# A change to a kernel

A Trainium2 kernel in raw Bass. Each change is traced through the code before it is run; then its result is given, and at the end why.

## The inputs

From the reference program:

~~~python
D_MODEL = 1024
BATCH = 1
SEQ = 128
DEPTH = 1
DEC_BATCH = 1
DEC_SEQ = 512
PAST_LEN = 128
GRID_W = 64
HEAD_DIM = 64
N_Q_HEADS = 8
N_KV_HEADS = 2
GQA_GROUP = N_Q_HEADS // N_KV_HEADS
D_ATTN = N_Q_HEADS * HEAD_DIM
D_KV = N_KV_HEADS * HEAD_DIM
RWKV_HEAD = 64
N_RWKV_HEADS = 8
D_RWKV = N_RWKV_HEADS * RWKV_HEAD
DECAY_LORA = 32
AAA_LORA = 32
GATE_LORA = 96
D_RWKV_IN = 3 * D_RWKV + 2 * DECAY_LORA + 2 * AAA_LORA + GATE_LORA
D_IN = D_ATTN + 2 * D_KV + D_RWKV_IN
D_MIX = D_ATTN + D_RWKV
RWKV_SPLITS = [D_RWKV, 2 * D_RWKV, 3 * D_RWKV, 3 * D_RWKV + 2 * DECAY_LORA, 3 * D_RWKV + 2 * DECAY_LORA + 2 * AAA_LORA]
N_GROUPS = 4
EXPERTS_PER_GROUP = 4
N_EXPERTS = N_GROUPS * EXPERTS_PER_GROUP
TOP_K_FINE = 2
D_EXPERT = 512
Q_BLOCK = 128
ROPE_THETA = 10000.0
NORM_EPS = 1e-6
GN_EPS = 64e-5
DECAY_SCALE = 0.6065306597
kernel_name = 'hymba_gqa_rwkv7_hmoe_diffusion_step'
~~~

The reference program's inputs, by name, type and shape:

~~~text
x_prompt: float32 [1, 128, 1024]
x_sample: float32 [1, 512, 1024]
cache_k: float32 [1, 1, 128, 2, 64]
cache_v: float32 [1, 1, 128, 2, 64]
state_rwkv: float32 [1, 1, 2, 8, 64, 64]
c: float32 [1, 1024]
c_ctx: float32 [1024]
w_mod: float32 [1, 1024, 6144]
b_mod: float32 [1, 6144]
norm1_g: float32 [1, 1024]
norm2_g: float32 [1, 1024]
w_in: float32 [1, 1024, 2528]
mu_shift: float32 [1, 2, 1760]
q_norm_g: float32 [1, 64]
k_norm_g: float32 [1, 64]
w0: float32 [1, 2, 512]
w_lora_up: float32 [1, 2, 32, 512]
a0: float32 [1, 2, 512]
a_lora_up: float32 [1, 2, 32, 512]
g_lora_up: float32 [1, 96, 512]
k_k: float32 [1, 512]
k_a: float32 [1, 512]
r_k: float32 [1, 8, 64]
ln_x_g: float32 [1, 512]
ln_x_b: float32 [1, 512]
w_out: float32 [1, 1024, 1024]
router_c: float32 [1, 1024, 4]
router_c_b: float32 [1, 4]
router_f: float32 [1, 1024, 16]
router_f_b: float32 [1, 16]
exp_gate: float32 [1, 16, 1024, 512]
exp_up: float32 [1, 16, 1024, 512]
exp_down: float32 [1, 16, 512, 1024]
~~~

## The kernel

This version passes the check below. Parts that the changes do not touch are left out, as marked.

~~~python
from contextlib import ExitStack
import numpy as np
import concourse.bass as bass
from concourse import mybir
F32 = mybir.dt.float32
I32 = mybir.dt.int32
ACT = mybir.ActivationFunctionType
ALU = mybir.AluOpType
AX = mybir.AxisListType
P = 128
D = 1024
KT = D // P
T_CTX, T_LAT = 128, 512
T = T_CTX + T_LAT
NTT = T // P
HD = 64
NQ, NKV = 8, 2
D_ATTN = NQ * HD
D_KV = NKV * HD
D_QKV = D_ATTN + 2 * D_KV
PAST = 128
D_RWKV = 512
NC4 = D_RWKV // P
LORA_IN = 128
GATE_LORA = 96
NET = 14
C = 64
NCH = T // C
# ... lines 29 to 32 left out
CAPQ = (4, 3, 5, 2, 2, 4, 2, 2, 4, 3, 3, 3, 3, 4, 2, 2)
# ... lines 34 to 43 left out
_CONST = {}
def _const_cols():
    at = 0
# ... lines 47 to 51 left out
        _CONST[name] = (at, n)
# ... lines 53 to 113 left out
        self.eng, self.sem, self.n = eng, sem, 0
# ... lines 115 to 118 left out
def build(nc, x_prompt, x_sample, cache_k, cache_v, state_rwkv, c, c_ctx, w_mod, b_mod, norm1_g, norm2_g, w_in,
# ... lines 120 to 123 left out
    with ctx:
        phase_sems = []
        def sem(name):
            one = nc.alloc_semaphore(name)
            phase_sems.append(one)
            return one
        top = [0]
        arena = ctx.enter_context(nc.sbuf_tensor("arena", [P, 53000], F32))
        ps = ctx.enter_context(nc.psum_tensor("ps", [P, 8, 512], F32))
        def view(at, *shape):
            n = int(np.prod(shape))
            assert at + n <= 53000, (at, n)
            v = arena[:, at:at + n]
            if len(shape) == 1:
                return v
            names = "abcdef"[:len(shape)]
            return v.rearrange("p (%s) -> p %s" % (" ".join(names), " ".join(names)), **dict(zip(names, shape)))
# ... lines 141 to 156 left out
        rope_c, rope_s = cst("rope_c", 4, HD), cst("rope_s", 4, HD)
# ... lines 158 to 161 left out
        a0v = take(2, NC4)
        kkv, kav, ka1v, rkv, lngv, lnbv = (take(NC4) for _ in range(6))
        gq, gk = take(HD), take(HD)
        LORA_AT = top[0]
        lora_w = take(D_RWKV)
        take(D_RWKV)
        lora_a = take(D_RWKV)
# ... lines 169 to 178 left out
        vcache = take(P)
# ... lines 180 to 183 left out
        CB = top[0]
        rws = view(CB, NET, T)
        qk = view(CB + NET * T, NTT, D_ATTN + D_KV)
        vv = view(CB + NET * T + NTT * (D_ATTN + D_KV), NTT, D_KV)
        R = CB + NET * T + NTT * D_QKV
        attn_d = nc.dram_tensor("attn_scratch", (P, NC4 * T), F32, kind="Internal").ap()
        bonus_d = nc.dram_tensor("bonus_scratch", (P, NC4 * T), F32, kind="Internal").ap()
# ... lines 191 to 194 left out
        at = R
# ... lines 196 to 229 left out
        def chunk_of(what):
# ... lines 231 to 234 left out
            lo, hi = ((0, 512), (512, 768))[j] if kind == "qkv" else (768 + 512 * j, min(768 + 512 * (j + 1), 2528))
# ... lines 236 to 246 left out
        mod_cp, mod2_mm, mod2_cp, red_mm, row_ok, row_tmp = (sem(n) for n in (
# ... lines 248 to 257 left out
        qkv_mm, q_ok, kv_ok, rw_mm, raw_ok, shift_ok = (sem(n) for n in ("qkv_mm", "q_ok", "kv_ok", "rw_mm", "raw_ok", "shift_ok"))
        st_cv, raw_zero = sem("st_cv"), sem("raw_zero")
        dve1, act1, pool1 = sem("dve1"), sem("act1"), sem("pool1")
        at = max(at, MIX_SUMS_END)
# ... lines 262 to 265 left out
        lw_in = view(CB + NET * T + NCH * NC4 * C, T)
        ksq = view(R + NTT * D + 640, NC4, T)
        rk40 = view(LORA_AT + 3 * D_RWKV, P)
        ksq_ok, n_mm, n_ok, nstd_ok, rec_ok, tanh_ok, ones_row = (sem(n) for n in (
            "ksq_ok", "n_mm", "n_ok", "nstd_ok", "rec_ok", "tanh_ok", "ones_row"))
        qT, kT = view(R, 4, T), view(R + 4 * T, T + PAST)
        rot1, rot2 = [htmp.rearrange("p a n -> p (a n)")[:, 640 * i:640 * i + 640] for i in range(2)]
        qn = view(R + NTT * D, NTT, 640)
        sq = qn
        hss, hrs = view(R + NTT * D + 3200, NTT, 10), view(R + NTT * D + 3250, NTT, 10)
        sq_ok, hss_ok, hstd_ok, qn_ok, kc_out, tq_mm, tq_ok = (sem(n) for n in (
            "sq_ok", "hss_ok", "hstd_ok", "qn_ok", "kc_out", "tq_mm", "tq_ok"))
        assert at <= 53000, at
# ... lines 279 to 285 stand in the diff
            (mu[:, 0, 0:13], col(mu_shift[0, 0, 0:13 * P])), (mu[:, 1, 0:13], col(mu_shift[0, 1, 0:13 * P])),
            (mu[0:96, 0, 13:14], mu_shift[0, 0, 13 * P:].rearrange("(p a) -> p a", a=1)),
            (mu[0:96, 1, 13:14], mu_shift[0, 1, 13 * P:].rearrange("(p a) -> p a", a=1)),
        ]
        small = [
            (kkv, col(k_k[0])), (kav, col(k_a[0])), (rkv, col(r_k[0].rearrange("h k -> (h k)"))),
# ... lines 292 to 301 left out
        for z in range(2):
            small += [(a0v[:, z, :], col(a0[0, z]))]
        def decay_logits(pe, tt):
            if tt == 0:
                pe.wait_ge(tanh_ok, 3)
                pe.wait_ge(ones_row, 2)
            if tt >= 2:
                pe.wait_ge(sigw_ok, 2 * tt - 2)
            for z in range(2):
                r_ = slice(64 * z, 64 * z + 33)
                pe.matmul(ps[:, 4 + 2 * (tt % 2) + z, :], lw_in[r_, tt * P:(tt + 1) * P], lora_w[r_, :], start=True, stop=True).then_inc(wl_mm, 1)
# ... lines 313 to 318 stand in the diff
                for tt in range(NTT):
                    src_x = x_prompt[0] if tt == 0 else x_sample[0, (tt - 1) * P:tt * P, :]
                    sp.dma_start(xs[:, tt, :], src_x).then_inc(ld_x[tt], 16)
                for n, (what, slot) in enumerate(order1):
                    src, w = chunk_of(what)
                    if held_by[what]:
# ... lines 325 to 327 left out
                        elif kind == "qkv":
# ... lines 329 to 377 left out
            def _(act):
# ... lines 379 to 402 left out
                def low_out(n):
                    m, e = width_of(E_ORDER[n]), E_ORDER[n]
                    act.wait_ge(rw_mm, n + 1)
                    for cc, (raw_at, t0, bank, w) in enumerate(((1, 0, 2 + n, T_CTX), (130, T_CTX, n, T_LAT))):
                        act.activation(raw[0:m, n, raw_at:raw_at + w], ps[0:m, bank, 0:w], ACT.Identity, bias=low_c[0:m, n, cc:cc + 1])
                        ins = act.activation(rws[0:m, e, t0:t0 + w], ps[0:m, bank, 0:w], ACT.Identity, bias=low_m[0:m, n, cc:cc + 1],
                                             scale=mu_c0[0:m, e:e + 1])
# ... lines 410 to 437 left out
                def qk_turned(tt):
                    act.wait_ge(tq_mm, tt + 1)
                    if tt == 0:
                        act.activation(kT[:, T:T + PAST], ps[:, 6, P:2 * P], ACT.Copy)
                    act.activation(kT[:, tt * P:(tt + 1) * P], ps[:, 6, 0:P], ACT.Copy)
                    act.activation(qT[:, :, tt * P:(tt + 1) * P], ps[:, 7, :].rearrange("p (j t) -> p j t", t=P),
                                   ACT.Copy).then_inc(tq_ok, 1)
# ... lines 445 to 450 stand in the diff
                    act.activation(raw[0:m, u, 1:129], ps[0:m, 2 + u, 0:T_CTX], ACT.Copy)
                    act.activation(raw[0:m, u, 130:642], ps[0:m, u, :], ACT.Copy)
                    act.activation(rws[0:m, e, 0:T_CTX], ps[0:m, 2 + u, 0:T_CTX], ACT.Copy, scale=mu_c0[0:m, e:e + 1])
                    act.activation(rws[0:m, e, T_CTX:], ps[0:m, u, :], ACT.Copy, scale=mu_c0[0:m, e:e + 1]).then_inc(raw_ok, 1)
                    if n - N_LOW < NTT:
                        qk_turned(n - N_LOW)
                    if n in COPY_AT:
                        g = COPY_AT[n]
                        act.wait_ge(mod2_mm, 4 * g + 4)
                        act.activation(modrow[:, g, :], ps[:, 4 + g, :], ACT.Copy).then_inc(mod2_cp, 1)
                    if n == 7:
                        act.wait_ge(qn_ok, NTT)
                        act.wait_ge(shift_ok, 2)
                        act.activation(gate_in[0:GATE_LORA, :], gate_in[0:GATE_LORA, :], ACT.Sigmoid)
                        for z in range(2):
                            act.activation(lw_in[64 * z:64 * z + 32, :], lora_in[32 * z:32 * z + 32, :], ACT.Tanh).then_inc(tanh_ok, 1)
                        act.wait_ge(tanh_ok, 2)
                        act.activation(lora_in[0:64, :], lora_in[64:128, :], ACT.Copy).then_inc(tanh_ok, 1)
                    if n == 10:
                        act.wait_ge(shift_ok, 10)
                        act.wait_ge(tq_mm, NTT)
                        for c4 in range(NC4):
                            act.activation(ksq[:, c4, :], rws[:, 4 + c4, :], ACT.Square, scale=kkv[:, c4:c4 + 1]).then_inc(ksq_ok, 1)
# ... lines 474 to 483 stand in the diff
                def scaled(tt):
                    one = slice(tt, tt + 1)
                    dve.wait_ge(act1, tt + 1)
                    dve.tensor_scalar(ssq[:, one], ssq[:, one], 1.0 / D, EPS, ALU.mult, ALU.add).then_inc(var_ok, 1)
# ... lines 488 to 533 left out
                def mixed(n):
                    e = E_ORDER[n]
                    m = width_of(e)
                    dve.wait_ge(raw_ok, n + 1)
                    r_, o = raw[0:m, n % 2, :], rws[0:m, e, :]
                    for k, off in ((0, 0), (1, 2)):
                        for (a, b), base in (((0, T_CTX), 0), ((T_CTX, T), T_CTX + 1)):
                            ins = dve.scalar_tensor_tensor(o[:, a:b], r_[:, base + off:base + off + b - a],
                                                           mu[0:m, k, e:e + 1], o[:, a:b], ALU.mult, ALU.add)
                            if k == 1 and a:
                                ins.then_inc(shift_ok, 1)
                            else:
                                ch(ins)
# ... lines 547 to 586 left out
                def turned_heads(tt):
                    x = qn[:, tt, :]
                    xh = x.rearrange("p (h d) -> p h d", d=HD)
                    q_out = x[:, 0:512].rearrange("p (j g d) -> p g j d", g=2, d=HD)
                    r1 = rot1.rearrange("p (h d) -> p h d", d=HD)
                    ch(dve.tensor_tensor(r1, qk[:, tt, :].rearrange("p (h d) -> p h d", d=HD),
                                         hrs[:, tt, :].unsqueeze(2).to_broadcast([P, 10, HD]), ALU.mult))
                    if tt == 0:
                        for g in range(2):
                            dve.tensor_tensor(q_out[:, g], r1[:, 4 * g:4 * g + 4], gq.unsqueeze(1).to_broadcast([P, 4, HD]), ALU.mult)
                        dve.tensor_tensor(xh[:, 8:10], r1[:, 8:10], gk.unsqueeze(1).to_broadcast([P, 2, HD]), ALU.mult).then_inc(qn_ok, 1)
                        dve.wait_ge(qn_ok, 1)
                        return
                    dve.tensor_tensor(xh[:, 0:8], r1[:, 0:8], gq.unsqueeze(1).to_broadcast([P, 8, HD]), ALU.mult)
                    ch(dve.tensor_tensor(xh[:, 8:10], r1[:, 8:10], gk.unsqueeze(1).to_broadcast([P, 2, HD]), ALU.mult))
                    cosb = rope_c[:, tt - 1, :].unsqueeze(1).to_broadcast([P, 10, HD])
                    dve.tensor_tensor(r1, xh, cosb, ALU.mult)
                    x4 = x.rearrange("p (h a d) -> p h a d", a=4, d=16)
                    o4 = rot2.rearrange("p (h a d) -> p h a d", a=4, d=16)
                    s4 = rope_s[:, tt - 1, :].rearrange("p (a d) -> p a d", a=4)
                    for k in range(4):
                        ins = dve.tensor_tensor(o4[:, :, k, :], x4[:, :, k ^ 1, :],
                                                s4[:, k, :].unsqueeze(1).to_broadcast([P, 10, 16]), ALU.mult)
                    ch(ins)
                    r2 = rot2.rearrange("p (h d) -> p h d", d=HD)
                    for g in range(2):
                        dve.tensor_tensor(q_out[:, g], r1[:, 4 * g:4 * g + 4], r2[:, 4 * g:4 * g + 4], ALU.add)
                    dve.tensor_tensor(xh[:, 8:10], r1[:, 8:10], r2[:, 8:10], ALU.add).then_inc(qn_ok, 1)
# ... lines 615 to 631 stand in the diff
                        if g == 0:
                            dve.tensor_tensor(row, ps[0:8, 6, :], brow2[0:8, g, :], ALU.add).then_inc(row_ok, 1)
                        else:
                            dve.wait_ge(ld_g2, 32)
                            dve.scalar_tensor_tensor(row, ps[0:8, 6, :], gain_rows[0:8, :], brow2[0:8, g, :], ALU.add, ALU.add).then_inc(row_tmp, 1)
                            dve.wait_ge(row_tmp, 1)
                            dve.tensor_tensor(row, row, g2row[0:8, :], ALU.mult).then_inc(row_ok, 1)
# ... lines 639 to 644 stand in the diff
                    pe.wait_ge(ld_ring[slot_of(what)], landed(what))
                    for k in range(KT):
                        g = k % 4
                        mm = pe.matmul(ps[32 * g:32 * g + 32, bank, :], cond32[:, k, 3 - row:35 - row], ring_of(what)[:, k, :],
# ... lines 649 to 729 left out
                def reduce_rows(g):
                    pe.wait_ge(mod2_cp, g + 1)
                    pe.wait_ge(ld_const2, 16)
                    if g:
                        pe.wait_ge(row_ok, g)
                    else:
                        pe.wait_ge(tq_ok, NTT)
                    pe.matmul(ps[0:8, 6, :], eye32[:, 0:8], modrow[:, g, :], start=True, stop=True).then_inc(red_mm, 1)
                def mod2(J):
                    four_columns(4 + J // 4, ("mod2", J), J % 4, J % 4 == 0, J % 4 == 3).then_inc(mod2_mm, 1)
                def turn_values(tt):
                    if tt >= 2:
                        pe.wait_ge(vt_ok, tt - 1)
# ... lines 743 to 748 stand in the diff
                    pe.wait_ge(ksq_ok, NC4)
                    for tt in range(NTT):
                        for c4 in range(NC4):
                            mm = pe.matmul(ps[32 * c4:32 * c4 + 32, 7, 0:P], nsel[:, 8 - 2 * tt:40 - 2 * tt], ksq[:, c4, tt * P:(tt + 1) * P],
                                           start=(tt == 0), stop=(tt == NTT - 1))
                    mm.then_inc(n_mm, 1)
# ... lines 755 to 767 left out
                for n, e in list(enumerate(E_ORDER))[N_LOW:]:
# ... lines 769 to 771 left out
                    u = n % 2
                    pe.wait_ge(raw_ok, n - 1)
                    for lo, hi, b in ((T_CTX, T, u), (0, T_CTX, 2 + u)):
# ... lines 775 to 892 stand in the diff
                for e in ZERO_LATE:
                    zero_region(sp, e, zrow)
                sp.dma_start(xg_d[SPARE_ROW:, :].rearrange("p (h n) -> p h n", n=512), zrow.unsqueeze(1).to_broadcast([P, 2, 512])).then_inc(z_done, 16)
                sp.dma_start(yg_d[STORED * P:, :].rearrange("(p b) (h n) -> p (b h) n", p=P, n=512),
                             zrow.unsqueeze(1).to_broadcast([P, 4, 512])).then_inc(z_done, 16)
                sp.wait_ge(z_done, 16 * (NE + 2))
            @block.gpsimd
            def _(pool):
                for u in range(2):
                    pool.wait_ge(st_row[u], 32)
                pool.memset(zrow, 0.0).then_inc(z_again, 1)
                pool.wait_ge(kkb_mm, NC4)
                pool.dma_start(mask_s.rearrange("p z a n -> p (z a n)"), consts[:, NCONST:NCONST + 8 * C]).then_inc(ld_mask, 16)
                pool.wait_ge(ld_mask, 16)
            @block.tensor
            def _(pe):
                def bonus_sums(c4):
# ... lines 910 to 922 stand in the diff
                        mm = pe.matmul(ps[:, tt // 4, (tt % 4) * P:(tt % 4 + 1) * P], bsel[32 * c4:32 * c4 + 32, tt],
# ... lines 924 to 943 stand in the diff
                        pe.wait_ge(siga_ok, 2 * NC4)
                    else:
                        pe.wait_ge(exps_ok, 2 * n + p)
                    for i, tt in enumerate(ROUND[p]):
                        mm = pe.matmul(ps[:, 7, i * P:(i + 1) * P], sigT[:, z, tt, c4 * P:(c4 + 1) * P], upto[:, z], start=True, stop=True)
                    mm.then_inc(cs_mm, 1)
                def scores(i):
                    L, j = PAIRS2[i]
# ... lines 952 to 958 stand in the diff
                    for g in range(2):
                        pe.matmul(ps[:, 2 * g + 1, 0:PAST], group(qT, g)[:, j, tok], group(kT, g)[:, T:T + PAST],
                                  start=True, stop=True).then_inc(s_mm, 1)
                def ctx_scores(g):
                    if g == 0:
                        pe.wait_ge(exps_ok, 4 * NC4)
                    else:
                        pe.wait_ge(cexp_ok, 4)
                    for j in range(4):
                        mm = pe.matmul(ps[:, 7, j * P:(j + 1) * P], group(qT, g)[:, j, 0:P], group(kT, g)[:, 0:P], start=True, stop=True)
                    mm.then_inc(xs_mm, 1)
                def turn(i, g):
                    n = 2 * i + g
                    pe.wait_ge(exp_ok, n + 1)
                    if n:
                        pe.wait_ge(pt_ok, n)
                    else:
                        pe.wait_ge(siga_ok, 2 * NC4)
# ... lines 977 to 979 left out
                    if k >= 0:
                        pe.wait_ge(inv_ok, k + 1)
                        for y in range(2):
                            mm = pe.matmul(ps[64 * y:64 * y + 64, 5, P:2 * P], rinv[:, 2 * k + y:2 * k + y + 1].to_broadcast([P, HD]), ident,
                                           start=True, stop=True)
                    mm.then_inc(pt_mm, 1)
                def values(i):
                    L, j = PAIRS2[i]
                    pe.wait_ge(pt_ok, 2 * i + 2)
                    if i:
                        pe.wait_ge(ev_ok, i)
                    for y in range(5):
                        for g in range(2):
# ... lines 993 to 1009 stand in the diff
                for i in range(NP2):
                    turn(i, 0)
                    if i + 1 < NP2:
                        scores(i + 1)
                    turn(i, 1)
                    if i == NP2 - 1:
                        pe.wait_ge(ops_done, 2 * NC4)
                        pe.wait_ge(exp_ok, 2 * NP2)
                        for n in range(4):
                            diag_blocks(pe, n, (n - n % 2, n - n % 2 + 1), n % 2).then_inc(first_mm, 1)
                    if i < NP2 - 2:
# ... lines 1021 to 1025 left out
                pe.wait_ge(cnorm_ok, 1)
                pe.wait_ge(pt_ok, 2 * NP2)
# ... lines 1028 to 1030 left out
                mm.then_inc(ct_mm, 1)
                values(NP2 - 1)
                pe.wait_ge(ct_ok, 1)
                for g in range(2):
                    mm = pe.matmul(ps[64 * g:64 * g + 64, 7, :], vv[:, 0, HD * g:HD * g + HD], probT_c[:, g].rearrange("p j t -> p (j t)"),
                                   start=True, stop=True)
                mm.then_inc(cpv_mm, 1)
            @block.scalar
            def _(act):
                def decays(k):
                    act.wait_ge(wl_mm, k + 1)
                    act.activation(sigT[:, k % 2, k // 2, :], ps[:, 4 + k % 4, :], ACT.Sigmoid).then_inc(sigw_ok, 1)
                def rates(c4):
# ... lines 1044 to 1050 stand in the diff
                        act.activation(part(z, K_, c4), part(z, B_, c4), ACT.Identity, bias=ka1v[:, c4:c4 + 1],
                                       scale=kav[:, c4:c4 + 1]).then_inc(kf_ok, 1)
                def exps(n, p):
                    c4, z = n // 2, 1 - n % 2
                    act.wait_ge(cs_mm, 2 * n + p + 1)
                    if n >= 2 and p == 0:
                        act.wait_ge(ops_done, n - 1)
                    last = C - 1 if z == 0 else 0
                    lo, hi = 2 * ROUND[p][0], 2 * ROUND[p][-1] + 2
                    sums = ps[:, 7, 0:(hi - lo) * C].rearrange("p (c t) -> p c t", t=C)
                    act.activation(part(z, R_, c4)[:, lo:hi], sums, ACT.Exp, scale=-DS)
                    act.activation(pc_all[:, z, c4, lo:hi], sums[:, :, last], ACT.Exp, scale=-DS)
                    act.activation(by_chunk(t_ei[n % 2])[:, lo:hi], sums, ACT.Exp, scale=DS).then_inc(exps_ok, 1)
                def ctx_exps(g):
                    act.wait_ge(cmax_ok, g + 1)
                    for j in range(4):
                        m = 32 + 4 * g + j
                        act.activation(prob_c[:, g, j], ps[:, 7, j * P:(j + 1) * P], ACT.Exp, bias=negmax[:, m:m + 1],
                                       accum_out=rsum[:, m:m + 1]).then_inc(cexp_ok, 1)
# ... lines 1070 to 1097 left out
                for i in range(NP2):
# ... lines 1099 to 1110 left out
                    if i in (5, 9, 13):
                        act.wait_ge(ev_ok, i - 1)
                        attn_store(i // 4, i // 4 - 1)
                for n in range(0, 4, 2):
                    act.wait_ge(first_mm, n + 2)
                    diag_out(act, Mx, slice(n, n + 2), n).then_inc(first_out, 1)
                ctx_exps(1)
                act.wait_ge(ct_mm, 1)
                act.activation(probT_c.rearrange("p g j t -> p g (j t)"), ps[:, 4:6, :], ACT.Copy).then_inc(ct_ok, 1)
                act.wait_ge(ev_ok, NP2)
                attn_store(NLAT, NLAT - 1)
                act.wait_ge(cpv_mm, 1)
                act.wait_ge(st_aT[0], 32)
                act.activation(attnT[0], ps[:, 7, :].rearrange("p (j t) -> p j t", t=P), ACT.Copy).then_inc(at_ok, 1)
                act.wait_ge(at_ok, 1)
                attn_store(0, NLAT)
                act.wait_ge(st_bo, 16)
                act.wait_ge(st_aT[0], 32)
                act.wait_ge(st_aT[1], 16)
# ... lines 1130 to 1139 stand in the diff
                    dve.wait_ge(bo_mm, c4 + 1)
                    v_ = halves(rws[:, 8 + c4, :])
                    dve.tensor_tensor(v_, two_banks(2), v_, ALU.mult).then_inc(bo_ok, 1)
                def unit_keys(c4):
                    dve.wait_ge(kkb_mm, c4 + 1)
                    dve.scalar_tensor_tensor(part(0, A_, c4), by_chunk(rws[:, 4 + c4, :]), kkv[:, c4:c4 + 1], by_chunk(whole(0)), ALU.mult, ALU.mult).then_inc(kk_ok, 1)
                def product(n, k):
                    c4, z = n // 2, 1 - n % 2
                    kk, ei = part(0, A_, c4), by_chunk(t_ei[n % 2])
                    R__, B__, K__, A__ = (part(z, i, c4) for i in (R_, B_, K_, A_))
                    if k == 0:
                        dve.wait_ge(siga_ok, 2 * c4 + 2)
                        dve.wait_ge(kf_ok, 2 * c4 + 2)
                        dve.tensor_tensor(B__, B__, kk, ALU.mult).then_inc(bk_ok, 1)
                    elif k == 1:
                        dve.tensor_tensor(K__, K__, by_chunk(rws[:, 4 + c4, :]), ALU.mult).then_inc(bk_ok, 1)
                    elif k == 2:
                        dve.wait_ge(exps_ok, 2 * n + 2)
                        dve.wait_ge(bk_ok, 2 * n + 1)
                        if n:
                            dve.wait_ge(ops_done, n)
                        k3, e3, a3 = kk, R__, A__
                        if z:
                            dve.tensor_copy(a3[:, :, C - 1:C], k3[:, :, C - 1:C])
                            dve.tensor_tensor(a3[:, :, 0:C - 1], k3[:, :, 0:C - 1], e3[:, :, 1:C], ALU.mult).then_inc(a_ok, 1)
# ... lines 1165 to 1171 left out
                    else:
                        dve.wait_ge(a_ok, n + 1)
                        dve.tensor_tensor(R__, R__, by_chunk(rws[:, c4, :]), ALU.mult).then_inc(ops_done, 1)
                def maximum(i, g):
                    n = 2 * i + g
                    dve.wait_ge(s_mm, n + 1)
                    dve.tensor_reduce(negmax[:, n:n + 1], score_banks(g), AX.X, ALU.max, negate=True).then_inc(max_ok, 1)
                def ctx_maximum(g):
                    dve.wait_ge(xs_mm, g + 1)
                    dve.tensor_reduce(negmax[:, 32 + 4 * g:36 + 4 * g], ps[:, 7, :].rearrange("p (j t) -> p j t", t=P), AX.X, ALU.max,
                                      negate=True).then_inc(cmax_ok, 1)
                def inverted(i):
                    dve.wait_ge(exp_ok, 2 * i + 2)
                    dve.reciprocal(rinv[:, 2 * i:2 * i + 2], rsum[:, 2 * i:2 * i + 2]).then_inc(inv_ok, 1)
                def divided(i):
                    L, j = PAIRS2[i]
                    if j == 0 and L >= 2:
                        dve.wait_ge(st_aT[L % 2], 16 * (L // 2))
# ... lines 1190 to 1201 stand in the diff
                maximum(0, 1)
                for i in range(NP2):
                    product(i // 2, 3 * (i % 2))
                    inverted(i)
                    if i >= 2:
                        divided(i - 2)
                    if i + 1 < NP2:
# ... lines 1209 to 1214 left out
                dve.wait_ge(ops_done, 2 * NC4)
# ... lines 1216 to 1218 left out
                dve.wait_ge(first_out, 2)
# ... lines 1220 to 1316 left out
        with nc.Block() as block:
            @block.sync
            def _(sp):
                assert steps_until(1, 0, 2) <= 2 and steps_until(0, 0, 4) <= 4
                assert steps_until(1, 7, NCH) <= 6 and steps_until(1, 4, 7) <= 8
                for s in range(2, STEPS):
# ... lines 1323 to 1326 left out
                    for k, done in enumerate((d1_mm, l5_mm, d2_mm)):
# ... lines 1328 to 1336 left out
                        else:
# ... lines 1338 to 1340 left out
                            to, src, got = (bonus2, bonus_d, ld_bo) if s < 8 else (attnX, attn_d, ld_at)
# ... lines 1342 to 1371 left out
            def _(pe):
# ... lines 1373 to 1383 left out
                def inner(s):
# ... lines 1385 to 1388 left out
                    for p in range(2):
                        for j in range(NC4):
                            h = p * NC4 + j
                            for z in range(2):
                                X = (T1 if z == 0 else T2)[g % 2]
# ... lines 1394 to 1704 left out
        for n in range(NE):
            at, to = sum(CAPQ[:n]), sum(CAPQ[:n + 1])
            FIRST_ROUND.append(at // 4)
            LAST_ROUND.append((to - 1) // 4)
            for r in range(at // 4, (to - 1) // 4 + 1):
                lo, hi = max(at, 4 * r), min(to, 4 * r + 4)
# ... lines 1711 to 1730 left out
        prod = small_view(NTT, NE)
# ... lines 1732 to 2653 left out
~~~

## The check

Each version is built for the chip and then run in the instruction-level simulator with its race detector on. The run must end, and the outputs must be finite and agree with the reference within bounds. A version can fail by a data race, a semaphore race, a deadlock, NaN or inf, wrong values, a read of memory that it has not written, or a refusal by the build. The simulator fills memory that was never written with NaN and refuses most reads of bytes that still belong to an earlier tile.

## Change 1, to the kernel above

~~~diff
--- before.py
+++ after.py
@@ -279,7 +279,8 @@
         vt = view(CB + NET * T, NTT, 2, NC4, C)
         vt_mm, vt_ok, wl_mm = sem("vt_mm"), sem("vt_ok"), sem("wl_mm")
         COPY_AT = {9: 0, 12: 1}
-        ROW_AT = {10: 0, 13: 1}
+        ROW_AHEAD = {11: 0, 13: 1}
+        VALUES_BESIDE = {3: (0, 1), 5: (2, 3), 7: (4,)}
         def col(v):
             return v.rearrange("(t p) -> p t", p=P)
         small_mu = [
@@ -313,6 +314,106 @@
         N_LOW = 2
         def width_of(e):
             return P if e < NET - 1 else GATE_LORA
+        CHM = R + 4 * T + T + PAST
+        chm = view(CHM, 2, NCH, NC4, 4, C)
+        at = CHM + 8 * NC4 * T
+        sigT = view(at, 2, NTT, D_RWKV)
+        prob_c, probT_c = view(at, 2, 4, P), view(at + 8 * P, 2, 4, P); at += 2 * NTT * D_RWKV
+        probT = view(at, 2, 2, 6, P); at += 2 * 2 * 6 * P
+        t_ei = [view(at, T), lw_in]; at += T
+        t_rk = [t_ei[0], probT.rearrange("p a g y t -> p (a g y t)")[:, 0:T]]
+        negmax, rsum, rinv = view(at, 40), view(at + 40, 40), view(at + 80, 40); at += 120
+        zrow = view(53000 - 512, 512)
+        assert at <= 53000 - 512, at
+        attnT = [view(_CONST["rope_c"][0], 4, P), rws[:, 12, 0:4 * P].rearrange("p (j t) -> p j t", t=P)]
+        prob = view(LORA_AT, 2, 640)
+        A_, R_, B_, K_ = range(4)
+        def side_of(z, j):
+            return z ^ (j % 2)
+        def place_of(z, k, j):
+            return 5 - k if side_of(z, j) and k >= B_ else k
+        z_again = sem("zrow_set")
+        (rk_ok, bo_mm, bo_ok, kkb_mm, kk_ok, sigw_ok,
+         al_mm, siga_ok, kf_ok, cs_mm, exps_ok, bk_ok, a_ok, ops_done, st_bo) = (sem(n) for n in (
+             "rk_ok", "bo_mm", "bo_ok", "kkb_mm", "kk_ok", "sigw_ok", "al_mm", "siga_ok", "kf_ok", "cs_mm", "exps_ok", "bk_ok", "a_ok", "ops_done", "st_bo"))
+        (xs_mm, cmax_ok, cexp_ok, cnorm_ok, ct_mm, ct_ok, cpv_mm, s_mm, max_ok, exp_ok, inv_ok, pt_mm, pt_ok, pv_mm, ev_ok, at_ok,
+         dve2) = (sem(n) for n in (
+             "ctx_s_mm", "ctx_max_ok", "ctx_exp_ok", "ctx_norm_ok", "ctx_turn_mm", "ctx_turn_ok", "ctx_pv_mm", "s_mm", "max_ok",
+             "exp_ok", "inv_ok", "pt_mm", "pt_ok", "pv_mm", "ev_ok", "at_ok", "dve2"))
+        st_aT, st_last = [sem("st_attn0"), sem("st_attn1")], nc.alloc_semaphore("st_attn_last")
+        NLAT = NTT - 1
+        PAIRS2 = [(L, j) for L in range(NLAT) for j in range(4)]
+        NP2 = len(PAIRS2)
+        def group(v, g):
+            return v[64 * g:64 * g + 64]
+        def value_tile(y, g):
+            return vv[:, 1 + y, HD * g:HD * g + HD] if y < 4 else vcache[:, HD * g:HD * g + HD]
+        def score_banks(g):
+            return ps[:, 2 * g:2 * g + 2, :].rearrange("p b n -> p (b n)")[:, 0:640]
+        def two_banks(b, m=P):
+            return ps[0:m, b:b + 2, 0:T // 2]
+        def rate_bank(z):
+            return 4 + 2 * z
+        def whole(b, n=T):
+            return ps[:, b:b + 2, :].rearrange("p b n -> p (b n)")[:, 0:n]
+        def divisors_with(i, g):
+            return NP2 - 1 if (i, g) == (NP2 - 1, 1) else i - 1 if g == 0 else -1
+        def divisors(i):
+            return probT[:, (i + 1) % 2, 0, 5] if i + 1 < NP2 else probT[:, i % 2, 1, 5]
+        def halves(v):
+            return v.rearrange("p (b n) -> p b n", b=2)
+        def by_chunk(v):
+            return v.rearrange("p (c t) -> p c t", t=C)
+        def part(z, k, c4):
+            return chm[:, z, :, c4, place_of(z, k, c4), :]
+        N_CTX = T_CTX // C
+        STEPS = NCH
+        NHEAD = 2 * NC4
+        def chunk_at(z, s):
+            f, n = (0, N_CTX) if s < N_CTX else (N_CTX, NCH - N_CTX)
+            i = s - f
+            return f + i if z == 0 else f + n - 1 - i
+        def rows(v, p):
+            return v[64 * p:64 * p + 64]
+        def kinds(k, z, s, j, p):
+            return rows(chm, p)[:, z, chunk_at(z, s), j, place_of(z, k, j), :]
+        def diagonal(v):
+            return v.rearrange("p (b x) -> p b x", b=2)[:, :, 0:512].rearrange("p b (i j) -> p b i j", i=16)[:, :, :, 0:16]
+        def diag_blocks(pe, s, banks, e):
+            for z in range(2):
+                still, moved = (A_, B_) if z == 0 else (B_, A_)
+                for j in range(NC4):
+                    at_c = e * 128 + j * 32
+                    for b in range(2):
+                        for p in range(2):
+                            q = 64 * side_of(z, j) + 32 * b
+                            mm = pe.matmul(ps[q:q + 32, banks[p], at_c:at_c + 32],
+                                           kinds(still, z, s, j, p)[:, 32 * b:32 * b + 32],
+                                           kinds(moved, z, s, j, p)[:, 32 * b:32 * b + 32], start=True, stop=True)
+            return mm
+        def diag_out(act, to, banks, e0):
+            return act.activation(to.rearrange("q c (p m) -> q p m c", p=2)[:, :, 4 * e0:4 * e0 + 8, :],
+                                  ps[:, banks, 0:256].rearrange("q p (m c) -> q p m c", m=8), ACT.Copy, scale=-1.0)
+        def solve(dve, ch, lo, hi):
+            O = diagonal(Of)
+            for i in range(lo, hi):
+                pr = prod[:, :, 0:i, 0:i]
+                column = Msf.rearrange("p (b x) -> p b x", b=2)[:, :, i:32 * i:32]
+                ch(dve.tensor_tensor(pr, column.unsqueeze(2).to_broadcast([P, 2, i, i]),
+                                     O[:, :, 0:i, 0:i].rearrange("p b j c -> p b c j"), ALU.mult))
+                ch(dve.tensor_reduce(O[:, :, i, 0:i], pr, AX.X, ALU.add))
+        MX0, MS0, OF0, PROD0 = (CB + n for n in (0, 1024, 2080, 3136))
+        SOLVE_END = CB + 3648
+        assert SOLVE_END <= CB + 8 * T
+        Mx, Msf, Of, prod = view(MX0, 32, 32), view(MS0, 2 * 528), view(OF0, 2 * 528), view(PROD0, 2, 16, 16)
+        EARLY = 13
+        first_mm, first_out, ld_mask = sem("first_diag_mm"), sem("first_diag_ok"), sem("ld_mask")
+        ROUND = ((0, 1, 2), (3, 4))
+        PV = 6
+        def weighted_keys(dve, c4):
+            if c4 >= 2:
+                dve.wait_ge(bo_mm, c4 - 1)
+            dve.scalar_tensor_tensor(t_rk[c4 % 2], rws[:, c4, :], rkv[:, c4:c4 + 1], rws[:, 4 + c4, :], ALU.mult, ALU.mult).then_inc(rk_ok, 1)
         with nc.Block() as block:
             @block.sync
             def _(sp):
@@ -445,6 +546,11 @@
                 act.wait_ge(ld_small, 16 * (len(small) + 8))
                 for n, e in list(enumerate(E_ORDER))[N_LOW:]:
                     m = P
+                    if n == NET - 1:
+                        for tt in range(NTT):
+                            act.wait_ge(vt_mm, tt + 1)
+                            act.activation(vt[:, tt].rearrange("q p j n -> q j p n"), ps[:, 2 * (tt % 2), :].rearrange("q (j p n) -> q j p n", j=NC4, p=2),
+                                           ACT.Copy).then_inc(vt_ok, 1)
                     u = n % 2
                     act.wait_ge(rw_mm, n + 1)
                     act.wait_ge(shift_ok, n - 1)
@@ -474,10 +580,6 @@
                     if n == 12:
                         act.wait_ge(n_ok, 1)
                         act.activation(rk40, rk40, ACT.Sqrt).then_inc(nstd_ok, 1)
-                for tt in range(NTT):
-                    act.wait_ge(vt_mm, tt + 1)
-                    act.activation(vt[:, tt].rearrange("q p j n -> q j p n"), ps[:, 2 * (tt % 2), :].rearrange("q (j p n) -> q j p n", j=NC4, p=2),
-                                   ACT.Copy).then_inc(vt_ok, 1)
             @block.vector
             def _(dve):
                 ch = Chain(dve, dve1)
@@ -615,17 +717,8 @@
                     dve.wait_ge(qn_ok, tt + 1)
                 turned_heads(0)
                 for n in range(N_LOW, NET):
-                    mixed(n)
-                    if n - N_LOW + 1 < NTT:
-                        turned_heads(n - N_LOW + 1)
-                    if n == NTT + 1:
-                        for z in range(2):
-                            dve.memset(lw_in[64 * z + 32:64 * z + 33, :], 1.0).then_inc(ones_row, 1)
-                    if n == 11:
-                        dve.wait_ge(n_mm, 1)
-                        dve.tensor_scalar(rk40, ps[:, 7, 0:P], 1e-12, None, ALU.add).then_inc(n_ok, 1)
-                    if n in ROW_AT:
-                        g = ROW_AT[n]
+                    if n in ROW_AHEAD:
+                        g = ROW_AHEAD[n]
                         row = mrow2[0:8, g, :]
                         dve.wait_ge(red_mm, g + 1)
                         dve.wait_ge(ld_brow[g], 32)
@@ -639,6 +732,16 @@
                     if n == 13:
                         dve.wait_ge(nstd_ok, 1)
                         dve.reciprocal(rk40, rk40).then_inc(rec_ok, 1)
+                        weighted_keys(dve, 0)
+                    mixed(n)
+                    if n - N_LOW + 1 < NTT:
+                        turned_heads(n - N_LOW + 1)
+                    if n == NTT + 1:
+                        for z in range(2):
+                            dve.memset(lw_in[64 * z + 32:64 * z + 33, :], 1.0).then_inc(ones_row, 1)
+                    if n == 11:
+                        dve.wait_ge(n_mm, 1)
+                        dve.tensor_scalar(rk40, ps[:, 7, 0:P], 1e-12, None, ALU.add).then_inc(n_ok, 1)
             @block.tensor
             def _(pe):
                 def four_columns(bank, what, row=0, first=True, last=True):
@@ -743,6 +846,13 @@
                     for j in range(NC4):
                         mm = pe.transpose(ps[:, 2 * (tt % 2), j * P:(j + 1) * P], rws[:, 8 + j, tt * P:(tt + 1) * P], ident)
                     mm.then_inc(vt_mm, 1)
+                def beside_last(k):
+                    if k == 3:
+                        reduce_rows(1)
+                        pe.wait_ge(raw_ok, NET - 1)
+                        pe.wait_ge(shift_ok, 10)
+                    for tt in VALUES_BESIDE.get(k, ()):
+                        turn_values(tt)
                 def norms():
                     pe.wait_ge(ld_const2, 16)
                     pe.wait_ge(tq_ok, NTT)
@@ -775,118 +885,17 @@
                         for k in range(KT):
                             mm = pe.matmul(ps[:, b, 0:hi - lo], ring_of(what)[:, k, (e % 4) * P:(e % 4) * P + P],
                                            hT[:, k, lo:hi], start=(k == 0), stop=(k == KT - 1))
+                            if n == NET - 1 and lo:
+                                beside_last(k)
                     mm.then_inc(rw_mm, 1)
                     if n - N_LOW < NTT:
                         turn_heads(n - N_LOW)
                     if n == 11:
                         norms()
-                    if n in ROW_AT:
-                        reduce_rows(ROW_AT[n])
+                    if n == 10:
+                        reduce_rows(0)
                     for J in MOD2_AT.get(n, ()):
                         mod2(J)
-                pe.wait_ge(raw_ok, 13)
-                pe.wait_ge(shift_ok, 10)
-                for tt in range(NTT):
-                    turn_values(tt)
-                pe.wait_ge(mod2_cp, 2)
-                decay_logits(pe, 0)
-        CHM = R + 4 * T + T + PAST
-        chm = view(CHM, 2, NCH, NC4, 4, C)
-        at = CHM + 8 * NC4 * T
-        sigT = view(at, 2, NTT, D_RWKV)
-        prob_c, probT_c = view(at, 2, 4, P), view(at + 8 * P, 2, 4, P); at += 2 * NTT * D_RWKV
-        probT = view(at, 2, 2, 6, P); at += 2 * 2 * 6 * P
-        t_ei = [view(at, T), lw_in]; at += T
-        t_rk = [t_ei[0], probT.rearrange("p a g y t -> p (a g y t)")[:, 0:T]]
-        negmax, rsum, rinv = view(at, 40), view(at + 40, 40), view(at + 80, 40); at += 120
-        zrow = view(53000 - 512, 512)
-        assert at <= 53000 - 512, at
-        attnT = [view(_CONST["rope_c"][0], 4, P), rws[:, 12, 0:4 * P].rearrange("p (j t) -> p j t", t=P)]
-        prob = view(LORA_AT, 2, 640)
-        A_, R_, B_, K_ = range(4)
-        def side_of(z, j):
-            return z ^ (j % 2)
-        def place_of(z, k, j):
-            return 5 - k if side_of(z, j) and k >= B_ else k
-        z_again = sem("zrow_set")
-        (rk_ok, bo_mm, bo_ok, kkb_mm, kk_ok, sigw_ok,
-         al_mm, siga_ok, kf_ok, cs_mm, exps_ok, bk_ok, a_ok, ops_done, st_bo) = (sem(n) for n in (
-             "rk_ok", "bo_mm", "bo_ok", "kkb_mm", "kk_ok", "sigw_ok", "al_mm", "siga_ok", "kf_ok", "cs_mm", "exps_ok", "bk_ok", "a_ok", "ops_done", "st_bo"))
-        (xs_mm, cmax_ok, cexp_ok, cnorm_ok, ct_mm, ct_ok, cpv_mm, s_mm, max_ok, exp_ok, inv_ok, pt_mm, pt_ok, pv_mm, ev_ok, at_ok,
-         dve2) = (sem(n) for n in (
-             "ctx_s_mm", "ctx_max_ok", "ctx_exp_ok", "ctx_norm_ok", "ctx_turn_mm", "ctx_turn_ok", "ctx_pv_mm", "s_mm", "max_ok",
-             "exp_ok", "inv_ok", "pt_mm", "pt_ok", "pv_mm", "ev_ok", "at_ok", "dve2"))
-        st_aT, st_last = [sem("st_attn0"), sem("st_attn1")], nc.alloc_semaphore("st_attn_last")
-        NLAT = NTT - 1
-        PAIRS2 = [(L, j) for L in range(NLAT) for j in range(4)]
-        NP2 = len(PAIRS2)
-        def group(v, g):
-            return v[64 * g:64 * g + 64]
-        def value_tile(y, g):
-            return vv[:, 1 + y, HD * g:HD * g + HD] if y < 4 else vcache[:, HD * g:HD * g + HD]
-        def score_banks(g):
-            return ps[:, 2 * g:2 * g + 2, :].rearrange("p b n -> p (b n)")[:, 0:640]
-        def two_banks(b, m=P):
-            return ps[0:m, b:b + 2, 0:T // 2]
-        def rate_bank(c4, z):
-            return 4 * (c4 % 2) + 2 * z
-        def whole(b, n=T):
-            return ps[:, b:b + 2, :].rearrange("p b n -> p (b n)")[:, 0:n]
-        def divisors_with(i, g):
-            return NP2 - 1 if (i, g) == (NP2 - 1, 1) else i - 1 if g == 0 else -1
-        def divisors(i):
-            return probT[:, (i + 1) % 2, 0, 5] if i + 1 < NP2 else probT[:, i % 2, 1, 5]
-        def halves(v):
-            return v.rearrange("p (b n) -> p b n", b=2)
-        def by_chunk(v):
-            return v.rearrange("p (c t) -> p c t", t=C)
-        def part(z, k, c4):
-            return chm[:, z, :, c4, place_of(z, k, c4), :]
-        N_CTX = T_CTX // C
-        STEPS = NCH
-        NHEAD = 2 * NC4
-        def chunk_at(z, s):
-            f, n = (0, N_CTX) if s < N_CTX else (N_CTX, NCH - N_CTX)
-            i = s - f
-            return f + i if z == 0 else f + n - 1 - i
-        def rows(v, p):
-            return v[64 * p:64 * p + 64]
-        def kinds(k, z, s, j, p):
-            return rows(chm, p)[:, z, chunk_at(z, s), j, place_of(z, k, j), :]
-        def diagonal(v):
-            return v.rearrange("p (b x) -> p b x", b=2)[:, :, 0:512].rearrange("p b (i j) -> p b i j", i=16)[:, :, :, 0:16]
-        def diag_blocks(pe, s, banks, e):
-            for z in range(2):
-                still, moved = (A_, B_) if z == 0 else (B_, A_)
-                for j in range(NC4):
-                    at_c = e * 128 + j * 32
-                    for b in range(2):
-                        for p in range(2):
-                            q = 64 * side_of(z, j) + 32 * b
-                            mm = pe.matmul(ps[q:q + 32, banks[p], at_c:at_c + 32],
-                                           kinds(still, z, s, j, p)[:, 32 * b:32 * b + 32],
-                                           kinds(moved, z, s, j, p)[:, 32 * b:32 * b + 32], start=True, stop=True)
-            return mm
-        def diag_out(act, to, banks, e0):
-            return act.activation(to.rearrange("q c (p m) -> q p m c", p=2)[:, :, 4 * e0:4 * e0 + 8, :],
-                                  ps[:, banks, 0:256].rearrange("q p (m c) -> q p m c", m=8), ACT.Copy, scale=-1.0)
-        def solve(dve, ch, lo, hi):
-            O = diagonal(Of)
-            for i in range(lo, hi):
-                pr = prod[:, :, 0:i, 0:i]
-                column = Msf.rearrange("p (b x) -> p b x", b=2)[:, :, i:32 * i:32]
-                ch(dve.tensor_tensor(pr, column.unsqueeze(2).to_broadcast([P, 2, i, i]),
-                                     O[:, :, 0:i, 0:i].rearrange("p b j c -> p b c j"), ALU.mult))
-                ch(dve.tensor_reduce(O[:, :, i, 0:i], pr, AX.X, ALU.add))
-        MX0, MS0, OF0, PROD0 = (CB + n for n in (0, 1024, 2080, 3136))
-        SOLVE_END = CB + 3648
-        assert SOLVE_END <= CB + 8 * T
-        Mx, Msf, Of, prod = view(MX0, 32, 32), view(MS0, 2 * 528), view(OF0, 2 * 528), view(PROD0, 2, 16, 16)
-        EARLY = 13
-        first_mm, first_out, ld_mask = sem("first_diag_mm"), sem("first_diag_ok"), sem("ld_mask")
-        ROUND = ((0, 1, 2), (3, 4))
-        PV = 6
-        with nc.Block() as block:
             @block.sync
             def _(sp):
                 sp.wait_ge(z_again, 1)
@@ -910,13 +919,15 @@
                     pe.wait_ge(rk_ok, c4 + 1)
                     if c4:
                         pe.wait_ge(bo_ok, c4)
+                    else:
+                        pe.wait_ge(raw_ok, NET)
+                        pe.wait_ge(vt_ok, NTT)
                     for hf in range(2):
                         mm = pe.matmul(ps[:, 2 + hf, 0:T // 2], blockones, t_rk[c4 % 2][:, hf * T // 2:(hf + 1) * T // 2], start=True, stop=True)
                     mm.then_inc(bo_mm, 1)
                 def spread_norm(c4):
                     if c4 == 0:
                         pe.wait_ge(rec_ok, 1)
-                        pe.wait_ge(vt_ok, NTT)
                     else:
                         pe.wait_ge(kk_ok, c4)
                     for tt in range(NTT):
@@ -924,20 +935,16 @@
                                        rk40[32 * c4:32 * c4 + 32, :], start=True, stop=True)
                     mm.then_inc(kkb_mm, 1)
                 def rate_logits(c4):
-                    if c4 == 0:
-                        pe.wait_ge(kk_ok, NC4)
-                        pe.wait_ge(bo_ok, NC4)
-                    elif c4 == 1:
-                        pe.wait_ge(sigw_ok, 2 * NTT)
-                    else:
-                        pe.wait_ge(siga_ok, 2 * c4 - 2)
-                    for hf in range(2):
-                        for z in range(2):
+                    for z in range(2):
+                        if c4:
+                            pe.wait_ge(siga_ok, 2 * c4 - 1 + z)
+                        else:
+                            pe.wait_ge(sigw_ok, 2 * NTT)
+                        for hf in range(2):
                             r_ = slice(64 * hf + 32 * z, 64 * hf + 32 * z + 32)
-                            mm = pe.matmul(ps[:, rate_bank(c4, z) + hf, 0:T // 2], lora_a[r_, c4 * P:(c4 + 1) * P],
+                            mm = pe.matmul(ps[:, rate_bank(z) + hf, 0:T // 2], lora_a[r_, c4 * P:(c4 + 1) * P],
                                            lora_in[r_, hf * T // 2:(hf + 1) * T // 2], start=True, stop=True)
-                            if hf == 1:
-                                mm.then_inc(al_mm, 1)
+                        mm.then_inc(al_mm, 1)
                 def running_sums(n, p):
                     c4, z = n // 2, 1 - n % 2
                     if n + p == 0:
@@ -952,7 +959,8 @@
                     if i:
                         pe.wait_ge(exp_ok, 2 * i)
                     else:
-                        pe.wait_ge(siga_ok, 2 * NC4 - 2)
+                        pe.wait_ge(kk_ok, NC4)
+                        pe.wait_ge(bo_ok, NC4)
                     tok = slice((L + 1) * P, (L + 2) * P)
                     for g in range(2):
                         pe.matmul(ps[:, 2 * g, :], group(qT, g)[:, j, tok], group(kT, g)[:, P:T], start=True, stop=True)
@@ -993,17 +1001,26 @@
                             mm = pe.matmul(ps[64 * g:64 * g + 64, PV, j * P:(j + 1) * P], value_tile(y, g),
                                            probT[:, i % 2, g, y], start=(y == 0), stop=(y == 4))
                     mm.then_inc(pv_mm, 1)
+                pe.wait_ge(mod2_cp, 2)
+                decay_logits(pe, 0)
+                pe.wait_ge(row_ok, 2)
+                pe.wait_ge(n_ok, 1)
                 decay_logits(pe, 1)
                 bonus_sums(0)
                 spread_norm(0)
-                for c4 in range(1, NC4):
-                    if c4 > 1:
-                        decay_logits(pe, c4)
-                    bonus_sums(c4)
-                    spread_norm(c4)
+                decay_logits(pe, 2)
+                bonus_sums(1)
+                decay_logits(pe, 3)
+                spread_norm(1)
                 decay_logits(pe, 4)
-                for c4 in range(NC4):
-                    rate_logits(c4)
+                bonus_sums(2)
+                rate_logits(0)
+                spread_norm(2)
+                rate_logits(1)
+                bonus_sums(3)
+                rate_logits(2)
+                spread_norm(3)
+                rate_logits(3)
                 scores(0)
                 running_sums(0, 0)
                 running_sums(0, 1)
@@ -1044,7 +1061,7 @@
                     for z in range(2):
                         act.wait_ge(al_mm, 2 * c4 + z + 1)
                         act.activation(part(z, B_, c4).rearrange("p (b c) t -> p b c t", b=2),
-                                       two_banks(rate_bank(c4, z)).rearrange("p b (c t) -> p b c t", t=C), ACT.Sigmoid, bias=a0v[:, z, c4:c4 + 1]).then_inc(siga_ok, 1)
+                                       two_banks(rate_bank(z)).rearrange("p b (c t) -> p b c t", t=C), ACT.Sigmoid, bias=a0v[:, z, c4:c4 + 1]).then_inc(siga_ok, 1)
                 def key_factors(c4):
                     act.wait_ge(siga_ok, 2 * c4 + 2)
                     for z in range(2):
@@ -1130,10 +1147,6 @@
             @block.vector
             def _(dve):
                 ch = Chain(dve, dve2)
-                def weighted_keys(c4):
-                    if c4 >= 2:
-                        dve.wait_ge(bo_mm, c4 - 1)
-                    dve.scalar_tensor_tensor(t_rk[c4 % 2], rws[:, c4, :], rkv[:, c4:c4 + 1], rws[:, 4 + c4, :], ALU.mult, ALU.mult).then_inc(rk_ok, 1)
                 def bonus(c4):
                     if c4 == 0:
                         dve.wait_ge(vt_mm, NTT)
@@ -1190,12 +1203,12 @@
                     dve.wait_ge(pv_mm, i + 1)
                     dve.wait_ge(pt_ok, min(2 * i + 3, 2 * NP2))
                     dve.tensor_tensor(attnT[L % 2][:, j], ps[:, PV, j * P:(j + 1) * P], divisors(i), ALU.mult).then_inc(ev_ok, 1)
-                weighted_keys(0)
-                weighted_keys(1)
+                dve.wait_ge(shift_ok, NET)
+                weighted_keys(dve, 1)
                 for c4 in range(NC4):
                     bonus(c4)
                     if c4 + 2 < NC4:
-                        weighted_keys(c4 + 2)
+                        weighted_keys(dve, c4 + 2)
                     unit_keys(c4)
                 dve.wait_ge(kk_ok, NC4)
                 maximum(0, 0)
~~~

### Trace

1. Hunks in order.
 - `ROW_AT` becomes `ROW_AHEAD = {11: 0, 13: 1}`, and `VALUES_BESIDE` is new.
 - The second phase's views, semaphores and helpers move above the first `nc.Block()`. `rate_bank` loses `c4` (banks 4-7 only). `weighted_keys` becomes shared.
 - ACT: the five `vt` evacuations move to the head of n = 13.
 - DVE: row sums and the `rk40` reciprocal go before `mixed(n)`. `weighted_keys(dve, 0)` runs at n = 13.
 - PE: `beside_last(k)` runs inside the n = 13 accumulation. `reduce_rows(0)` stays at n = 10. The tail waits go.
 - The second `with nc.Block()` disappears, so the two phases share one block.
 - PE second part: new waits in `bonus_sums`, `rate_logits` and `scores`, and a new interleaving.
 - ACT uses `rate_bank(z)`. DVE adds `dve.wait_ge(shift_ok, NET)`.

2. Do the transposes disturb the open group at n = 13? There u = 1, so the latent part accumulates in bank 1 and the context part later in bank 3. `turn_values` uses bank `2 * (tt % 2)`: 0, 2, 0, 2, 0. `reduce_rows(1)` uses bank 6. The Trainium skill's PSUM page says a first-matmul clear covers only its own bank and quadrants, so bank 1 keeps its bits. `rw_mm` is attached to the outer `mm` of the context pass. No disturbance.

3. Are banks 0 and 2 free there? n = 12 used them, and `pe.wait_ge(raw_ok, NET - 1)` is 13, reached after ACT read both for n = 12. Trips tt = 2, 3, 4 wait `vt_ok` 1, 2, 3, matching the bank's previous reader. Inputs `rws[8..11]` hang on `shift_ok` 10, the count the removed tail used.

4. Could n = 13 deadlock? PE at k = 3 needs `mod2_cp` 2, `row_ok` 1 and `raw_ok` 13. ACT gives `raw_ok` 13 and the copy at n = 12, needing `shift_ok` 11 from `mixed(10)`. DVE gives `row_ok` 1 at the head of n = 11, needing `red_mm` 1 from PE's n = 10. ACT then waits `n_ok` (DVE n = 11, after `norms`) and does `vt`. PE's `vt_ok` waits go up to 3, each supplied by ACT after `vt_mm`. ACT then waits `rw_mm` 14. DVE at n = 13 waits `red_mm` 2 and `nstd_ok` 1, then `raw_ok` 14. The chain is acyclic.

5. Does `vt` overwrite live `qk`? They overlap from `CB + NET * T`. The last `turned_heads(4)` is at DVE n = 5, and ACT waits `qn_ok` NTT at n = 7. `lw_in` starts 2560 words later, exactly past `vt`.

6. `weighted_keys(0)` reads `rws[0]` and `rws[4]`. Squares of `rws[4..7]` and transposes of `rws[8..11]` need only `shift_ok` 10, so 0..3 fit positions 10..13; their order is in lines left out. If `rws[0]` is at 10, is its write finished, as the skill says the drain does not make a same-engine read safe? `mixed(12)` waited for `raw_ok` 13, and ACT's n = 12 waits `shift_ok` 11. Ordered through ACT.

7. The barrier's removal: banks first. `decay_logits(0)` writes banks 4 and 5 after `mod2_cp` 2. `decay_logits(1)` writes 6 and 7 after `row_ok` 2 and `n_ok` 1, the last readers of those. `bonus_sums(0)` writes 2 and 3 after `raw_ok` 14 and `vt_ok` 5. `spread_norm(0)` writes 0 and 1 behind the same waits. Every bank is covered.

8. SBUF after the removal. R = CB + 12800. `chm` is R+3328..23808, `sigT` up to R+28928, `probT` up to R+32000, `t_ei[0]` up to R+32640. PE reads of `hT` and ring finish before the first `wl_mm`, since matmuls complete in program order. `rates(0)` writes `chm` after `bonus_sums(2)`, thus after `rk_ok` 3, which follows `shift_ok` 14; `ksq` is finished with too.

9. At least two writes can precede `shift_ok` 14. `decays(0)` writes `sigT` after `wl_mm` 1 while `mixed(13)` may read `raw`. `weighted_keys(0)` writes `t_ei[0]` while PE reads the ring and ACT writes `raw`. Where `raw` and the ring lie is in lines left out, so the overlap is undetermined. A `kc_out` store from `qn[:, 0]` is another unseen wait: `chm` covers R+5120..5760. These remain possible races.

10. Rate banks: `rate_logits(0)` waits `sigw_ok` 10, so all decay banks are read. For c4 = 1, z = 0 waits `siga_ok` 1 and z = 1 waits 2; for c4 = 3 the waits are 5 and 6. Each equals the prior reader of that pair. The two `hf` row tiles write different banks, so no same-bank row-tile conflict arises. `al_mm` on hf = 1 covers hf = 0 by in-order completion.

11. PE order bonus0, spread0, ..., bonus2, rate0, spread2, rate1, bonus3, rate2, spread3, rate3 against DVE order bonus, weighted, unit: `bonus_sums(2)` needs `rk_ok` 3 and `bo_ok` 2, `spread_norm(2)` needs `kk_ok` 2, `bonus_sums(3)` needs `bo_ok` 3. DVE supplies them in turn. `rates` and `key_factors` wait only on `al_mm` and `siga_ok`. One question: `rate_logits(1)` waits `siga_ok` 1 before `bonus_sums(3)`, so an ACT wait for `bo_ok` 4 ahead of `rates(0)`, for the bonus store, would close a cycle. ACT's main order is in lines left out, and nothing printed shows such a wait.

12. `scores(0)` writes banks 0-3 after `kk_ok` 4 and `bo_ok` 4, the last readers, as rates no longer use them. `running_sums` and `turn` still wait `siga_ok` 8 for banks 4-7. `prob` overlays `lora_a`, whose readers precede the scores on PE.

13. Names: `weighted_keys` uses `rk_ok`, `bo_mm` and `t_rk`, all defined before the block. `shift_ok` and `raw_ok` both reach 14, one per n.

14. Weighing: every printed wait counts out. The riskiest accesses are the early `sigT` and `t_ei[0]` writes, whose layout is unseen; on the printed side the riskiest is `bonus_sums(0)` over banks 2 and 3, closed by `pe.wait_ge(raw_ok, NET)` and `pe.wait_ge(vt_ok, NTT)`. A pass is forecast, with a data race the likeliest alternative.

Verdict before the run: it passes the check (chance of passing: 63 in 100).

### Result

The version failed with a data race.

~~~text
RaceCondition: Single-core race (core 0)
WRITE(arena) without proper synchronization with prior op READ(arena) that updates kc_out to 16, but this WRITE only waited on kc_out >= 0. The prior op is SDMA packets on HWDGE queue of SP (qSPDynamicHW) engines 0,1,2,3,4,5,6,7,8,9,10,11,12,13,14,15 (#36 on engine 0).
Prior Instruction I-105 :  SP DMACopy out=[dt.float32@out_2_dram_set:[[128, 128], [1, 128]]] in=[dt.float32@arena_set+24689:[[53000, 128], [1, 128]]] queue=qSPDynamicHW mode=Copy oob_is_err=True cce_op=AluOpType.bypass single_packet=False ant_dge_precooked=True  update:S[kc_out]+=16
Current Instruction I-2560 : DVE TensorScalarPtr wait:S[kkb_mm]>=2 out=[dt.float32@arena_set+22641:[[53000, 128], [1024, 10], [1, 64]]] in=[dt.float32@arena_set+9457:[[53000, 128], [1, 640]], dt.float32@arena_set+2848:[[53000, 128], [1, 1]], dt.float32@ps_set:[[4096, 128], [1, 640]]] op0=AluOpType.mult reverse0=False op1=AluOpType.mult reverse1=False apply_transpose=False is_tensor_scalar_addr=False is_scalar_tensor_tensor=True is_tensor_tensor_scan=False negate_second_output=False  update:S[kk_ok]++1
~~~

## Trying a fix

Step 9 found it. With R = 19057, the `kc_out` store reads 24689, `qn[:, 0]`'s key columns; `unit_keys(1)` starts at 22641, and its third run, 2 * 1024 further, is 24689. Removing the block boundary exposed this. DVE must wait `kc_out` 16, which also orders later writers.

~~~diff
--- before.py
+++ after.py
@@ -1205,4 +1205,5 @@
                     dve.tensor_tensor(attnT[L % 2][:, j], ps[:, PV, j * P:(j + 1) * P], divisors(i), ALU.mult).then_inc(ev_ok, 1)
                 dve.wait_ge(shift_ok, NET)
+                dve.wait_ge(kc_out, 16)
                 weighted_keys(dve, 1)
                 for c4 in range(NC4):
~~~

The wait precedes every `unit_keys`. ACT's later `exps` writes into the same words follow `kk_ok` 4 through PE's `scores(0)` and `running_sums`, so they are ordered too. The store depends on finished head work, so a deadlock is unlikely. remaining risk is another access that the boundary ordered, such as a row store, whose layout is in lines left out, or the early `zrow` fill. Chance of passing: 72 in 100.

The patched version passed the check.

The run confirms that `kc_out` 16 removes the race and builds no deadlock; the patched version was not run on a chip. The patch cures the fault and keeps the whole change. The wait stands earlier than it must: `weighted_keys(dve, 1)` and all else that DVE runs after it and before `unit_keys(1)` now also wait for the store, though none of these writes its words. A wait in `unit_keys` at `c4 == 1` would do as well; it was not run.

## Why change 1 failed

By the Trainium skill's DMA page, only the full 16 shows that every engine of a DMA has finished, and the completion semaphore is the ordering that a kernel has. In the passing kernel the first block ended before this code, likely with a wait in lines left out; the deleted second `with nc.Block()` took that order away.

A chip is exposed too: a late store could send overwritten keys to `out_2`. The stored keys are ready once `turned_heads(0)` is done, so the store is likely issued much earlier (its lines are left out) and a hit may be rare; not run.

The trace in hindsight. Step 9 reached the place: "A `kc_out` store from `qn[:, 0]` is another unseen wait: `chm` covers R+5120..5760." It then left it as a possible race, and step 14 dropped it, ranking `sigT` and `t_ei[0]` instead.

Step 8 was incomplete: it weighed only `rates(0)` as an early `chm` writer. The `unit_keys` calls also write `chm`, at `part(0, A_, c4)`. `unit_keys(0)` comes before `rates(0)`, because `bonus_sums(2)` waits for `bo_ok` 2 from `bonus(1)`, and no printed wait holds `unit_keys(1)` behind `rates(0)`. Working out which `chm` chunk covers R + 5632 gives chunk 2, `c4` 1, kinds A_ and R_, and so the first writer to order.

The overlaps in step 9 on `sigT` and `t_ei[0]` are not named by the message. The patched version keeps those lines and passed, so they were not faults that the checker finds.

To carry over. When a change merges two blocks into one, list every buffer of the first phase that a DMA or an engine may still read or write, and find by address the accesses of the second phase that conflict with it. Each must be ordered after the earlier access, directly or through another engine; for a DMA, a wait for the full count of its completion semaphore starts that order.
